# A change to a kernel

A Trainium2 kernel in raw Bass. Each change is traced through the code before it is run; then its result is given, and at the end why.

## The inputs

From the reference program:

~~~python
D_MODEL = 2048
BATCH = 1
SEQ = 256
DEPTH = 1
CHUNK = 64
SB_HEADS = 8
SB_HEAD_DIM = 128
SB_WIDTH = SB_HEADS * SB_HEAD_DIM
SB_QBLOCK = 128
HG_HEADS = 8
HG_KEY_DIM = 128
HG_VAL_DIM = 128
HG_WIDTH = HG_HEADS * HG_KEY_DIM
HG_VWIDTH = HG_HEADS * HG_VAL_DIM
RMS_EPS = 1e-6
PEER_HEADS = 8
PEER_HALF = 128
PEER_QDIM = 2 * PEER_HALF
N_KEYS = 128
N_EXPERTS = N_KEYS * N_KEYS
PEER_TOPK = 16
PEER_TOKBLOCK = 128
DEEPNORM_ALPHA = (2.0 * DEPTH) ** 0.25
DEEPNORM_BETA = (8.0 * DEPTH) ** -0.25
LN_EPS = 1e-5
IN_SIZES = (SB_WIDTH, SB_WIDTH, SB_WIDTH,
            HG_WIDTH, HG_WIDTH, HG_VWIDTH, HG_VWIDTH,
            D_MODEL, D_MODEL)
IN_OFFSETS = tuple(int(v) for v in np.cumsum(IN_SIZES)[:-1])
D_IN = int(sum(IN_SIZES))
kernel_name = "hybrid_sb_hgrn2_peer_deepnorm_block"
_drawn_inputs = setup_inputs
def setup_inputs(seed: int = 0) -> dict:
    key = jax.random.key(seed)
    ks = jax.random.split(key, 20)
    def nrm(k, shape, scale):
        return jax.random.normal(k, shape, jnp.float32) * scale
    L = DEPTH
    return {
        "x": nrm(ks[0], (BATCH, SEQ, D_MODEL), 1.0),
        "c": nrm(ks[1], (BATCH, D_MODEL), 1.0),
        "w_ada": nrm(ks[2], (L, D_MODEL, 6 * D_MODEL), 0.5 * D_MODEL ** -0.5),
        "b_ada": nrm(ks[3], (L, 6 * D_MODEL), 0.01),
        "w_in": nrm(ks[4], (L, D_MODEL, D_IN), D_MODEL ** -0.5),
        "hg_lb_logits": nrm(ks[5], (DEPTH + 1, HG_WIDTH), 0.1),
        "hg_norm_g": 1.0 + nrm(ks[6], (L, HG_VWIDTH), 0.02),
        "w_branch_a": nrm(ks[7], (L, SB_WIDTH, D_MODEL), SB_WIDTH ** -0.5),
        "w_branch_b": nrm(ks[8], (L, HG_VWIDTH, D_MODEL), HG_VWIDTH ** -0.5),
        "w_out": nrm(ks[9], (L, D_MODEL, D_MODEL), DEEPNORM_BETA * D_MODEL ** -0.5),
        "ln1_g": 1.0 + nrm(ks[10], (L, D_MODEL), 0.02),
        "ln1_b": nrm(ks[11], (L, D_MODEL), 0.02),
        "peer_wq": nrm(ks[12], (L, D_MODEL, PEER_HEADS * PEER_QDIM), D_MODEL ** -0.5),
        "peer_subkeys": nrm(ks[13], (L, PEER_HEADS, 2, N_KEYS, PEER_HALF), PEER_HALF ** -0.5),
        "peer_u": nrm(ks[14], (L, N_EXPERTS, D_MODEL), D_MODEL ** -0.5),
        "peer_v": nrm(ks[15], (L, N_EXPERTS, D_MODEL), DEEPNORM_BETA),
        "ln2_g": 1.0 + nrm(ks[16], (L, D_MODEL), 0.02),
        "ln2_b": nrm(ks[17], (L, D_MODEL), 0.02),
    }
def setup_inputs(seed=0):
    import zlib
    import numpy as np
    out = dict(_drawn_inputs(seed))
    spreads = {}
    factors = {'hg_norm_g': 3.181, 'ln2_g': 2.899, 'ln2_b': 2.826}
    for name, (base, spread) in spreads.items():
        noise = np.random.default_rng([zlib.crc32(name.encode()), seed]).standard_normal(out[name].shape)
        drawn = base * np.exp(spread * noise) if base else spread * noise
        out[name] = __import__('jax').numpy.asarray(drawn.astype(out[name].dtype))
    for name, factor in factors.items():
        out[name] = (out[name] * factor).astype(out[name].dtype)
    return out
~~~

## The kernel

This version passes the check below. Parts that the changes do not touch are left out, as marked.

~~~python
# ... lines 1 to 3 stand in the diff
import concourse.bass as bass
from concourse import mybir
F32 = mybir.dt.float32
U32 = mybir.dt.uint32
ALU = mybir.AluOpType
ACT = mybir.ActivationFunctionType
AX_X = mybir.AxisListType.X
ds = bass.ds
P = 128
TOKENS = 256
BLOCKS = TOKENS // P
D_MODEL = 2048
KT = D_MODEL // P
HEADS = 8
HEAD_DIM = 128
COLS = 256
PAIRS = HEADS * HEAD_DIM // COLS
CHUNK = KT * COLS
# ... lines 22 to 24 left out
TOPK = 16
SLOTS = HEADS * TOPK
N_KEYS = 128
U_RING, V_RING = 4, 6
DENSE = 32
FIRST_DENSE = N_KEYS - DENSE
GATHERED = FIRST_DENSE * N_KEYS
BATCH = 512 // DENSE
BATCHES = TOKENS // BATCH
MASKS = 8
QUADS = 4
# ... lines 36 to 44 left out
EARLY_STEPS = KT // 2
# ... lines 46 to 57 left out
C_BEFORE = C_LATER + P
C_LEVELS = C_BEFORE + 3 * P
# ... lines 60 to 69 left out
    before = c[:, C_BEFORE:C_LEVELS].reshape(P, 3, P)
# ... lines 71 to 84 left out
        self.engine, self.sem, self.base, self.n = engine, sem, 0, 0
    def step(self, instruction):
        instruction.then_inc(self.sem, 1)
        self.n += 1
    def settle(self):
        self.engine.wait_ge(*self.reached())
    def reached(self):
        return self.sem, self.base + self.n
    def link(self, instruction):
        self.step(instruction)
        self.settle()
    @contextmanager
    def loop(self, count, steps):
        before = self.base + self.n
        with self.engine.Fori(0, count) as i:
            self.base, self.n = i * steps + before, 0
            yield i
            assert self.n == steps, (self.n, steps)
        self.base, self.n = before + count * steps, 0
def block_kernel(nc, consts, x_rows, x_t, cond_cols, ada_early, ada_late, bias_cols, bias_late, w_early, weights, lb_logits, norm_gain,
                 ln_rows, subkeys_t, expert_u, expert_v, dense_u, x_mid, out):
    with ExitStack() as ctx:
        def sb(name, shape, dt=F32):
            return ctx.enter_context(nc.sbuf_tensor(name, shape, dt))
        def sem(name):
            return ctx.enter_context(nc.semaphore(name))
        from_one = []
        def sem1(name):
            from_one.append(sem(name))
            return from_one[-1]
        arena = sb("arena", [P, 7 * CHUNK])
# ... lines 116 to 120 left out
        h2_t = arena[:, 6 * CHUNK:7 * CHUNK].rearrange("p (k t) -> p k t", k=KT)
        ln1 = arena[:, 4 * CHUNK:5 * CHUNK].rearrange("p (a n) -> p a n", a=2)
        buf_a = sb("buf_a", [P, CHUNK])
        h_t = buf_a[:].rearrange("p (k t) -> p k t", k=KT)
        xr = buf_a[:].rearrange("p (b n) -> p b n", b=BLOCKS)
# ... lines 126 to 129 left out
        h2 = buf_b[:].rearrange("p (b n) -> p b n", b=BLOCKS)
# ... lines 131 to 135 left out
        row = D_MODEL
# ... lines 137 to 144 stand in the diff
        cst = sb("cst", [P, C_END])
        ident, ones = cst[:, C_IDENT:C_ONES], cst[:, C_ONES:C_LATER]
        later = cst[:, C_LATER:C_BEFORE]
        before = cst[:, C_BEFORE:C_LEVELS]
# ... lines 149 to 172 left out
        gates = mod_rows[:, spare:spare + BLOCKS * SLOTS].rearrange("p (b s) -> p b s", b=BLOCKS)
# ... lines 174 to 178 left out
        work = sb("work", [P, WORK])
        at = [0]
        def part(n):
            at[0] += n
            assert at[0] <= WORK, at[0]
            return work[:, at[0] - n:at[0]]
# ... lines 185 to 200 left out
        sk = part(2048).rearrange("p (c n) -> p c n", c=2 * HEADS)
        pq_t = [part(512) for _ in range(2)]
        out_term = pq_t[0].rearrange("p (b n) -> p b n", b=BLOCKS)
        rest = part(256).rearrange("p (c n) -> p c n", c=2)
        cand = part(256).rearrange("p (a c) -> p a c", a=TOPK)
# ... lines 206 to 212 stand in the diff
        pos = sb("pos", [P, TOPK], U32)
        hilo = sb("hilo", [P, 2, TOPK], U32)
        expert = sb("expert", [P, BLOCKS, SLOTS], U32)
        late = pq_t[0][:, 0:256].rearrange("p (c n) -> p c n", c=2)
        act, gel, wgt = part(TOPK), part(TOPK), part(TOPK)
        wgt_q = part(TOPK)
# ... lines 219 to 224 stand in the diff
        s_const, s_x, s_cols = sem("const_loaded"), sem("x_loaded"), sem("cols_loaded")
        s_bias = sem("late_bias_loaded")
        loaded = [sem(f"slot{s}_loaded") for s in range(4)]
        used = [sem1(f"slot{s}_used") for s in range(4)]
        ada_loaded = [sem(f"ada{s}_loaded") for s in range(2)]
        ada_used = [sem1(f"ada{s}_used") for s in range(2)]
        dve_step, act_step = sem("vector_steps"), sem("scalar_steps")
        early_loaded = [sem(f"early{s}_loaded") for s in range(2)]
        early_used = [sem1(f"early{s}_used") for s in range(2)]
# ... lines 234 to 240 left out
        s_hq, s_hv, s_eg, s_g, s_x3 = sem("hq_ready"), sem("hv_ready"), sem("g_exp"), sem1("g_ready"), sem("factors")
        s_lv, s_lvr, s_sc = sem("level_products"), sem("levels_read"), sem1("hgrn_scores")
        s_cr, s_crr, s_o, s_rs = sem("cross_products"), sem("cross_ready"), sem("o_products"), sem("rstd_ready")
        s_on, s_tr, s_bt = sem("o_normed"), sem("o_transposed"), sem1("hgrn_ready")
        s_ea, s_eb, s_a, s_am, s_bm = sem1("ga_exp"), sem1("gb_exp"), sem("branch_a"), sem1("a_merged"), sem1("b_merged")
        s_mm, s_row, s_mg = sem("mod_row_products"), sem1("mod_rows_ready"), sem1("merged_ready")
        s_xr, s_ln, s_sk = sem("x_rows_loaded"), [sem("ln1_loaded"), sem("ln2_loaded")], sem("subkeys_loaded")
        s_cen = sem("rows_read")
        s_x1, s_mid, s_xq = sem("x_mid_ready"), sem("x_mid_stored"), sem("x_quads_loaded")
# ... lines 250 to 263 stand in the diff
        v_used = [sem1(f"v{s}_used") for s in range(V_RING)]
        s_gel, s_wgt, s_out = sem("gelu_ready"), sem("spread_weights_ready"), sem("out_stored")
        block = ctx.enter_context(nc.Block())
        halves = [slice(0, D_MODEL // 2), slice(D_MODEL // 2, D_MODEL)]
        def wait_alone(engine, sem, value):
            engine.wait_ge(sem, value)
            engine.nop(nofuse=True)
        F_ATTN = (4, 4, 4, 4)
        F_HGRN = tuple(n + m * 2 for n, m in zip(F_ATTN, (1, 1, 1, 0)))
        F_GATE = tuple(n + PAIRS for n in F_HGRN)
# ... lines 274 to 294 stand in the diff
            sp.dma_start(cols[:, 128:160], bias_cols).then_inc(s_cols, 16)
            sp.dma_start(logits, lb_logits).then_inc(s_cols, 16)
            sp.dma_start(norm_col, norm_gain).then_inc(s_cols, 16)
            for g in range(EARLY_STEPS):
                for a in range(2):
                    n = 2 * g + a
                    s = n % 4
                    sp.wait_ge(used[s], 1 + n // 4)
                    sp.dma_start(arena[:, s * CHUNK:(s + 1) * CHUNK], ada_early[n * P:(n + 1) * P, :]).then_inc(loaded[s], 16)
# ... lines 304 to 350 left out
        def _(pool):
# ... lines 352 to 368 left out
            def gather_row(table, indices, n, e, slots, row_used, row_loaded):
                row = n * TOPK + e
# ... lines 371 to 373 left out
                pool.indirect_dma_start(slots[row % ring], None, table,
                                        bass.IndirectOffsetOnAxis(ap=indices[:, n // HEADS, column:column + 1], axis=0),
                                        bounds_check=GATHERED - 1, oob_is_err=False)\
                    .then_inc(row_loaded[row % ring], 16)
            def gather_u(n, e):
                gather_row(expert_u, expert, n, e, u_slot, u_used, u_loaded)
            def gather_v(n, e):
                gather_row(expert_v, expert_q, n, e, v_slot, v_used, v_loaded)
            for b in range(BLOCKS):
                pool.wait_ge(s_x1, b + 1)
                pool.dma_start(x_mid[b * P:(b + 1) * P, :], xr[:, b]).then_inc(s_mid, 16)
# ... lines 385 to 402 stand in the diff
        def _(act_e):
# ... lines 404 to 406 left out
            run(cond_sig, cond_in, ACT.Exp, scale=-1.0).then_inc(s_sig, 1)
            act_e.wait_ge(s_cond, 1)
            run(logits, logits, ACT.Exp).then_inc(s_sig, 1)
# ... lines 410 to 489 left out
            for b in range(BLOCKS):
                act_e.wait_ge(s_std, b + 1)
                me.link(run(ln_log[b], ln_mv[b][:, 0:1], ACT.Copy, scale=-1.0))
# ... lines 493 to 510 stand in the diff
            def rstd_of_groups(turn, first, last):
                act_e.wait_ge(s_spread, turn + 1)
# ... lines 513 to 520 stand in the diff
                run(row_t[:, t], ps[:, 6, 0:P], ACT.Copy)
                run(col_t[:, t], ps[:, 6, P:2 * P], ACT.Copy)
                run(minus_col_t[:, t], ps[:, 6, P:2 * P], ACT.Copy, scale=-1.0)
                run(gate_t[:, t], ps[:, 6, 2 * P:3 * P], ACT.Copy)
                run(minus_gate_t[:, t], ps[:, 6, 2 * P:3 * P], ACT.Copy, scale=-1.0).then_inc(s_slot, 1)
            def mask_cols(t):
                if t >= MASKS:
                    act_e.wait_ge(s_gmm, t - MASKS + 1)
                act_e.wait_ge(s_slot, t // P + 1)
# ... lines 530 to 557 stand in the diff
                rstd_of_groups(1 + g, QUADS + g, QUADS + g + 1)
        LEVEL_BANKS = (3, 5, 0, 3)
        @block.tensor
        def _(pe):
            mm = nc.tensor.matmul
            def project_t(bank, slot, rhs, tiles=KT, first=0, halves=range(2)):
                for c in halves:
                    for k in range(tiles):
                        last = mm(ps[:, bank, c * TOKENS:(c + 1) * TOKENS], ring[slot][:, first + k, c * P:(c + 1) * P],
                                  rhs[:, k, :], start=(k == 0), stop=(k == tiles - 1))
                return last
# ... lines 569 to 575 left out
            for g in range(EARLY_STEPS):
# ... lines 577 to 581 left out
                for k in range(2):
                    pe.wait_ge(s_h, 2 * g + k + 1)
                    for c in range(EARLY_TILES):
                        first, end = g == 0 and k == 0, g == EARLY_STEPS - 1 and k == 1
# ... lines 586 to 717 left out
            for i in range(2):
                for s in range(4):
# ... lines 720 to 722 left out
                    project_rows(s, s, merged_t).then_inc(used[s], 1)
                    if i == 0:
                        spread_mod_rows(((4, 5, 6), (7, 8), (9, 10), (11, 12))[s])
            for b in range(BLOCKS):
                pe.wait_ge(s_h2, b + 1)
                for g in range(4):
                    if b:
                        pe.wait_ge(s_h2t, (b - 1) * 4 + g + 1)
                    for k in range(4):
                        last = nc.tensor.transpose(ps[:, 4 + g, k * P:(k + 1) * P], h2[:, b, (4 * g + k) * P:(4 * g + k + 1) * P], ident)
# ... lines 733 to 751 stand in the diff
                pe.wait_ge(v_loaded[row % V_RING], 16 * (row // V_RING + 1))
                for j in range(QUADS):
                    last = mm(ps[j * GROUP:(j + 1) * GROUP, n // HEADS * QUADS + g, :], spread_w[n % 2][:, e, :],
                              v_slot[row % V_RING][:, j * QCOLS:(j + 1) * QCOLS],
                              start=n % HEADS == 0 and e % QUADS == 0, stop=False, skip_group_check=True)
                last.then_inc(v_used[row % V_RING], 1)
            def mean_of_quads(turn, groups, column, source, ready, done):
                pe.wait_ge(ready, turn + 1)
                for a in groups:
                    last = mm(ps[:, a, column:column + 1], mean_quads, source[:, a:a + 1], start=True, stop=True, skip_group_check=True)
                last.then_inc(done, 1)
            def means(turn, groups):
# ... lines 764 to 771 stand in the diff
                    pe.wait_ge(dense_loaded[a % 2], 16 * (a // 2 + 1))
                    if a > 1:
                        pe.wait_ge(s_dact, a - 1)
                tile = dense_slot[a % 2].rearrange("p (k j) -> p k j", k=KT)
                for k in range(4 * q, 4 * q + 4):
                    last = mm(ps[:, 4 + a % 2, 0:TOKENS], tile[:, k, :], h2_t[:, k, :], start=k == 0, stop=k == KT - 1)
                if q == 3:
                    last.then_inc(dense_used[a % 2], 1)
# ... lines 780 to 792 left out
            def transpose_choice(b):
# ... lines 794 to 797 left out
                nc.tensor.transpose(ps[:, 6, 2 * P:3 * P], gates[:, b, :], ident).then_inc(s_tok, 1)
            def spread_gates(t):
                i = t // BATCH
                if t % BATCH == 0:
                    pe.wait_ge(s_rowm, i + 1)
                    if i > 1:
                        pe.wait_ge(s_dw, i - 1)
                if t % 2 == 0:
                    pe.wait_ge(s_col, t // 2 + 1)
                else:
# ... lines 808 to 815 stand in the diff
                    pe.wait_ge(s_gt, BLOCKS * HEADS)
                    for b in range(BLOCKS):
                        transpose_choice(b)
# ... lines 819 to 825 stand in the diff
                    for t in TOKENS_AT.get((n, e), ()):
# ... lines 827 to 835 stand in the diff
                    if n == BLOCKS * HEADS and e >= QUADS and e % QUADS == 3:
# ... lines 837 to 840 left out
        def _(dve):
# ... lines 842 to 859 left out
            for g in range(EARLY_STEPS):
# ... lines 861 to 863 left out
                for a in range(2):
# ... lines 865 to 868 left out
                    for r in range(KT // 2):
                        factor = cond[:, a * KT // 2 + r:a * KT // 2 + r + 1]
                        if a == 0 and r == 0:
                            row = v.tensor_scalar(total, tile[:, r], factor, None, ALU.mult)
# ... lines 873 to 1042 left out
            for b in range(BLOCKS):
                dve.wait_ge(s_xn, b + 1)
                me.link(v.tensor_tensor(xr[:, b], xr[:, b], ln1[:, 0], ALU.mult))
                v.tensor_tensor(xr[:, b], xr[:, b], ln1[:, 1], ALU.add).then_inc(s_x1, 1)
# ... lines 1047 to 1052 left out
            def strike(values, indices, source, reduced):
                for j in range(len(source)):
# ... lines 1055 to 1083 stand in the diff
                wait_alone(dve, *me.reached())
                pairs, pairs_left = [cand.rearrange("p a c -> p (a c)")], [onehot[:, 0:256]]
                best8([best], pairs)
# ... lines 1087 to 1093 stand in the diff
                me.link(v.tensor_tensor(onehot.rearrange("p (k a) -> p k a", a=TOPK), spread(hilo_f, 2 * TOPK),
                                        iota.unsqueeze(1).to_broadcast([P, 2 * TOPK, TOPK]), ALU.is_equal))
                yield
                for c in range(2):
# ... lines 1098 to 1114 stand in the diff
                row = n * TOPK + e
                s = row % U_RING
                if row:
                    dve.wait_ge(u_used[(row - 1) % U_RING], 2 + (row - 1) // U_RING)
                dve.wait_ge(u_loaded[s], 16 * (row // U_RING + 1))
                v.tensor_tensor_reduce(out=products[n > 0], in0=u_slot[s], in1=h2[:, n // HEADS], scale=1.0, scalar=0.0,
                                       op0=ALU.mult, op1=ALU.add, accum_out=act[:, e:e + 1]).then_inc(u_used[s], 1)
            def to_quads(target, source):
                for k in range(QUADS):
                    for g in range(QUADS):
                        last = v.tensor_copy(target(k, g), source(k, g))
# ... lines 1126 to 1128 left out
            def experts_to_quads(b, heads):
                grouped = expert_q[:, b, :].rearrange("p (h g q) -> p h g q", h=HEADS, g=QUADS)
                by_slot = expert[:, b, :].rearrange("p (h k q) -> p h k q", h=HEADS, k=QUADS)
                to_quads(lambda k, g: grouped[k * GROUP:(k + 1) * GROUP, heads, g, :],
                         lambda k, g: by_slot[g * GROUP:(g + 1) * GROUP, heads, k, :]).then_inc(s_exq, 1)
            def weigh(n):
                dve.wait_ge(s_gel, n + 1)
                h = n % HEADS
                me.link(v.tensor_tensor(wgt, gel, gates_left[:, n // HEADS, h * TOPK:(h + 1) * TOPK], ALU.mult))
                me.link(to_quads(lambda k, g: wgt_q[k * GROUP:(k + 1) * GROUP, g * QUADS:(g + 1) * QUADS],
                                 lambda k, g: wgt[g * GROUP:(g + 1) * GROUP, k * QUADS:(k + 1) * QUADS]))
                if n > 1:
                    row = (n - 1) * TOPK - 1
                    dve.wait_ge(v_used[row % V_RING], 2 + row // V_RING)
                v.tensor_tensor(spread_w[n % 2], same_token.unsqueeze(1).to_broadcast([P, TOPK, GROUP]),
                                wgt_q.unsqueeze(2).to_broadcast([P, TOPK, GROUP]), ALU.mult).then_inc(s_wgt, 1)
                dve.wait_ge(s_wgt, n + 1)
            def add_to_rows(turn, groups):
                dve.wait_ge(s_xq, 16 * QUADS)
                dve.wait_ge(s_dv, 1)
                for a in groups:
                    b, g = a // QUADS, a % QUADS
                    row = (b * HEADS + HEADS - 1) * TOPK + (g + 1) * QUADS - 1
# ... lines 1152 to 1160 left out
            def squares_about_mean(turn, groups):
                own = slice(groups[0], groups[-1] + 1)
# ... lines 1163 to 1175 left out
            def block0_rows():
                yield from add_to_rows(0, range(QUADS))
# ... lines 1178 to 1204 stand in the diff
                    dve.wait_ge(s_gmm, (i - 1) * BATCH)
                v.tensor_tensor(row_mask[i % 2], keys[:, FIRST_DENSE:N_KEYS].unsqueeze(1).to_broadcast([P, BATCH, DENSE]),
                                row_t[:, i * BATCH:(i + 1) * BATCH].unsqueeze(2).to_broadcast([P, BATCH, DENSE]), ALU.is_equal).then_inc(s_rowm, 1)
            def mask_cols(t):
                if t >= MASKS:
                    dve.wait_ge(s_gmm, t - MASKS + 1)
# ... lines 1211 to 1270 stand in the diff
                squares_about_mean(1 + g, [QUADS + g])
# ... lines 1272 to 1321 left out
~~~

## The check

Each version is built for the chip and then run in the instruction-level simulator with its race detector on. The run must end, and the outputs must be finite and agree with the reference within bounds. A version can fail by a data race, a semaphore race, a deadlock, NaN or inf, wrong values, a read of memory that it has not written, or a refusal by the build. The simulator fills memory that was never written with NaN and refuses most reads of bytes that still belong to an earlier tile. The race detector takes semaphore waits and drains, with what follows from them, as order. Queue order serves between TensorE's matmuls and transposes, except in the row-tile case below; on another engine it does not order a compute instruction's write after an earlier compute instruction's read, whatever the distance. It also counts as data races, when nothing orders them, two engines on one PSUM bank and 32-partition quadrant, reads included; two matmuls from different row tiles of one tiling mode into one bank and quadrant; and two Pool instructions in which different Q7 cores both read or both write the same 16 partitions, the cores being counted from each operand's start partition. A wait on an engine's compute instruction covers its earlier compute instructions. Most reads of SBUF or PSUM bytes last written under another tensor's name are refused, padding included.

## Change 1, to the kernel above

~~~diff
--- before.py
+++ after.py
@@ -1,3 +1,4 @@
+import itertools
 import math
 from contextlib import ExitStack, contextmanager
 import numpy as np
@@ -137,8 +138,9 @@
         u_slot = [arena[:, s * row:(s + 1) * row] for s in (4, 5, 6, 7)]
         v_slot = [arena[:, s * row:(s + 1) * row] for s in (8, 9, 10, 11)] + [shift2, scale2]
         dense_slot = [arena[:, s * row:(s + 1) * row] for s in (2, 3)]
-        dense_act = [buf_a[:].rearrange("p (a t) -> p a t", t=TOKENS), arena[:, 0:CHUNK].rearrange("p (a t) -> p a t", t=TOKENS)]
+        dense_act = [arena[:, 0:CHUNK].rearrange("p (a t) -> p a t", t=TOKENS), buf_a[:].rearrange("p (a t) -> p a t", t=TOKENS)]
         late_scores = gate1.rearrange("p (c n) -> p c n", c=2 * HEADS)
+        kept_scores = [xr[:, 0].rearrange("p (c n) -> p c n", c=2 * HEADS), late_scores]
         col_mask = gate1[:, 0:MASKS * N_KEYS].rearrange("p (r n) -> p r n", r=MASKS)
         row_mask = [gate1[:, MASKS * N_KEYS + n * 512:MASKS * N_KEYS + (n + 1) * 512].rearrange("p (t a) -> p t a", t=BATCH) for n in range(2)]
         ln2q = gate1[:, 0:2 * QCOLS].rearrange("p (a c) -> p a c", a=2)
@@ -206,7 +208,7 @@
         onehot = part(512)
         top_v = part(32).rearrange("p (c k) -> p c k", c=2)
         top_if = part(32).rearrange("p (c k) -> p c k", c=2)
-        best, soft = part(TOPK), part(TOPK)
+        best = part(TOPK)
         hilo_f, expert_f = part(32), part(32)
         soft_sum = part(1)
         top_i = sb("top_i", [P, 2, TOPK], U32)
@@ -219,6 +221,7 @@
         gates_left = part(BLOCKS * SLOTS).rearrange("p (b s) -> p b s", b=BLOCKS)
         col_t = part(TOKENS)
         distance = [pq_t[1][:, n * N_KEYS:(n + 1) * N_KEYS] for n in range(2)]
+        raw_act = [pq_t[0][:, n * TOKENS:(n + 1) * TOKENS] for n in range(2)]
         products = [xr[:, 1], sk.rearrange("p c n -> p (c n)")]
         expert_q = sb("expert_q", [P, BLOCKS, SLOTS], U32)
         ps = ctx.enter_context(nc.psum_tensor("ps", [P, 8, 512], F32))
@@ -250,14 +253,14 @@
         s_mean, s_avg, s_dev, s_spread = sem("quad_means"), sem("row_means"), sem("quad_variances"), sem("row_variances")
         s_y, s_var, s_std, s_xn, s_fin = sem1("out_added"), sem("ln_var"), sem("ln_rstd"), sem("x_normed"), sem("rows_final")
         s_h2, s_h2p, s_h2t = sem("h2_ready"), sem("h2_transposed"), sem("h2t_ready")
-        s_pq, s_ks, s_top, s_late = sem("pq_ready"), sem("key_scores"), sem1("scores_read"), sem1("late_scores_kept")
+        s_pq, s_ks, s_kept = sem("pq_ready"), sem("key_scores"), sem("scores_kept")
         s_sd, s_se, s_ex, s_gt = sem("soft_in"), sem("soft_exp"), sem("experts_ready"), sem("gates_ready")
         s_exq = sem("experts_in_quads")
         dense_loaded = [sem(f"dense{s}_loaded") for s in range(2)]
         dense_used = [sem1(f"dense{s}_used") for s in range(2)]
         s_dact, s_tok, s_slot = sem("dense_act_ready"), sem("choice_transposed"), sem("choice_by_slot")
         s_col, s_colv, s_rowm, s_gmm, s_dw = sem("col_masks_act"), sem("col_masks_dve"), sem("row_masks"), sem("gate_products"), sem("dense_weights")
-        s_dv = sem("dense_v_added")
+        s_dv, s_raw = sem("dense_v_added"), sem1("raw_act_used")
         u_loaded = [sem(f"u{s}_loaded") for s in range(U_RING)]
         u_used = [sem1(f"u{s}_used") for s in range(U_RING)]
         v_loaded = [sem(f"v{s}_loaded") for s in range(V_RING)]
@@ -274,21 +277,38 @@
         F_OUT = tuple(n + m * GATES for n, m in zip(F_GATE, (1, 1, 1, 0)))
         F_QUERY = tuple(n + 2 for n in F_OUT)
         F_END = tuple(n + m * 4 for n, m in zip(F_QUERY, (1, 1, 0, 0)))
-        EARLY_DENSE = 4
-        FIRST_MASKS = 6
-        late_steps = [(n, e) for n in range(1, 6) for e in range(1, TOPK, 2)]
-        dense_steps = [(n, e) for n in range(1, 6) for e in range(TOPK)]
+        FIRST_MASKS = 5
+        FIRST_BESIDE = 7
+        choice_steps = [(n, e) for n in range(0, 5) for e in range(TOPK) if e % 4 < 3]
+        dense_steps = [(n, e) for n in range(1, HEADS + 1) for e in range(TOPK)][FIRST_BESIDE + 1:-4]
         mask_steps = [(n, e) for n in range(FIRST_MASKS, HEADS + 1) for e in range(TOPK)]
-        v_steps = [(n, e) for n in range(HEADS + 2, 2 * HEADS - 1) for e in range(TOPK)]
-        def shares(steps, first, last):
-            count = last - first
-            return {step: range(first + i * count // len(steps), first + (i + 1) * count // len(steps)) for i, step in enumerate(steps)}
-        DENSE_U_AT = shares(dense_steps, 4 * EARLY_DENSE, 4 * DENSE)
-        DENSE_V_AT = shares(v_steps, 0, 4 * DENSE)
-        TOKENS_AT = {(FIRST_MASKS + t * 3 // BATCH // TOPK, t * 3 // BATCH % TOPK): [] for t in range(TOKENS)}
-        for t in range(TOKENS):
-            TOKENS_AT[FIRST_MASKS + t * 3 // BATCH // TOPK, t * 3 // BATCH % TOPK].append(t)
-        SOFT_AT = {late_steps[5 * h + 3]: [h] for h in range(HEADS)}
+        v_steps = [(n, e) for n in range(HEADS + 2, HEADS + 6) for e in range(TOPK)]
+        def shares(steps, count):
+            return {step: range(i * count // len(steps), (i + 1) * count // len(steps)) for i, step in enumerate(steps)}
+        DENSE_U_AT = shares(dense_steps, 4 * DENSE)
+        DENSE_V_AT = shares(v_steps, 4 * DENSE)
+        TOKENS_AT = shares(mask_steps, TOKENS)
+        SOFT_AT = {choice_steps[4 * k - 2]: k for k in range(6, BLOCKS * HEADS)}
+        ACT_DELAY, MIX_DELAY = 2, 6
+        row_order = [(n, e) for n in range(BLOCKS * HEADS) for e in range(TOPK)]
+        GELU_AT, MIXED_AT, DONE_TOKENS = {}, {}, {}
+        for step, pieces in DENSE_U_AT.items():
+            for i in pieces:
+                if i % 4 == 3:
+                    GELU_AT.setdefault(row_order[min(row_order.index(step) + ACT_DELAY, row_order.index((HEADS, TOPK - 1)))], []).append(i // 4)
+        mixed = done = 0
+        WEIGH_AT, DONE_TILES = {}, {}
+        for step in row_order[:row_order.index((HEADS, TOPK - 1)) + 1]:
+            if step in mask_steps and mask_steps.index(step) >= MIX_DELAY and mask_steps.index(step) % 4 == MIX_DELAY % 4:
+                WEIGH_AT[step] = mixed
+                DONE_TILES[mixed] = done
+                mixed += 1
+            for a in GELU_AT.get(step, ()):
+                MIXED_AT.setdefault(step, []).append(a)
+                DONE_TOKENS[a] = mixed * BATCH
+                done += 1
+        DONE_TILES[mixed] = done
+        assert done == DENSE and mixed == BATCHES - 1, (done, mixed)
         @block.sync
         def _(sp):
             sp.dma_start(cols[:, 0:16], cond_cols).then_inc(s_cols, 16)
@@ -385,18 +405,19 @@
             wait_alone(pool, s_ex, 1)
             for e in range(TOPK):
                 gather_u(0, e)
-                if e == U_RING:
-                    wait_alone(pool, s_exq, 1)
-                if e >= U_RING and e % 2:
-                    gather_v(0, (e - U_RING) // 2)
+            wait_alone(pool, s_exq, 1)
+            for e in range(V_RING):
+                gather_v(0, e)
             for n in range(1, BLOCKS * HEADS):
                 wait_alone(pool, s_ex, n + 1)
                 for e in range(TOPK):
                     gather_u(n, e)
-                    if e == 0 and n in (2, HEADS + 1):
-                        wait_alone(pool, s_exq, 2 + n // HEADS)
-                    if n > 1 or e >= (TOPK - U_RING) // 2:
+                    if e == 0 and n in (2, 5, HEADS + 1):
+                        wait_alone(pool, s_exq, (2, 5, HEADS + 1).index(n) + 2)
+                    if n > 1:
                         gather_v(n - 1, e)
+                    elif e + V_RING < TOPK:
+                        gather_v(0, e + V_RING)
             for e in range(TOPK):
                 gather_v(BLOCKS * HEADS - 1, e)
         @block.scalar
@@ -493,18 +514,10 @@
                 me.link(run(ln_log[b], ln_log[b], ACT.Copy, scale=ln_rstd[b]))
                 act_e.wait_ge(s_cen, b + 1)
                 run(xr[:, b], xr[:, b], ACT.Identity, bias=ln_log[b], scale=ln_rstd[b]).then_inc(s_xn, 1)
-            with me.loop(2, 0) as i:
-                for s in range(4):
-                    act_e.wait_ge(used[s % 2], i * 2 + (1 + F_QUERY[s % 2] + s // 2 + 1))
-                    run(pq_t[s % 2], ps[:, s % 2, :], ACT.Copy).then_inc(s_pq, 1)
-                    act_e.wait_ge(s_ks, i * 4 + (s + 1))
-                    run(late_scores[:, ds((i * 4 + s) * 2, 2), :], ps[:, 4 + s % 2, 0:256].rearrange("p (c n) -> p c n", c=2), ACT.Copy)\
-                        .then_inc(s_late, 1)
-                    act_e.wait_ge(s_sd, i * 4 + (s + 1))
-                    run(soft, soft, ACT.Exp).then_inc(s_se, 1)
-            def soft_exp(n):
-                act_e.wait_ge(s_sd, n)
-                run(soft, soft, ACT.Exp).then_inc(s_se, 1)
+            def soft_exp(k):
+                own = gates[:, k // HEADS, k % HEADS * TOPK:(k % HEADS + 1) * TOPK]
+                act_e.wait_ge(s_sd, k + 1)
+                run(own, own, ACT.Exp).then_inc(s_se, 1)
             def gelu(n):
                 act_e.wait_ge(u_used[U_RING - 1], n * (TOPK // U_RING) + (1 + TOPK // U_RING))
                 run(gel, act, ACT.Gelu).then_inc(s_gel, 1)
@@ -513,8 +526,19 @@
                 me.link(run(q_log[:, first:last], ps[:, first:last, 1], ACT.Ln, bias=ln_eps))
                 run(q_rstd[:, first:last], q_log[:, first:last], ACT.Exp, scale=-0.5).then_inc(s_std, 1)
             def dense_gelu(a):
+                done = DONE_TOKENS[a]
                 act_e.wait_ge(dense_used[a % 2], 2 + a // 2)
-                run(dense_act[a // 16][:, a % 16, :], ps[:, 4 + a % 2, 0:TOKENS], ACT.Gelu).then_inc(s_dact, 1)
+                if a == 16:
+                    act_e.wait_ge(s_ex, HEADS)
+                if done < TOKENS:
+                    last = run(dense_act[a // 16][:, a % 16, done:TOKENS], ps[:, 4 + a % 2, done:TOKENS], ACT.Gelu)
+                if done:
+                    if done < TOKENS:
+                        me.step(last)
+                    earlier = sum(DONE_TOKENS[x] > 0 for x in range(a - 1))
+                    act_e.wait_ge(s_raw, 1 + earlier)
+                    last = run(raw_act[a % 2][:, 0:done], ps[:, 4 + a % 2, 0:done], ACT.Gelu)
+                last.then_inc(s_dact, 1)
             def choice_by_slot(b):
                 t = slice(b * P, (b + 1) * P)
                 act_e.wait_ge(s_tok, b + 1)
@@ -530,28 +554,38 @@
                 me.link(run(distance[t // 2 % 2], keys, ACT.Abs, bias=minus_col_t[:, t:t + 1]))
                 run(col_mask[:, t % MASKS], distance[t // 2 % 2], ACT.Relu, bias=gate_t[:, t:t + 1], scale=minus_gate_t[:, t:t + 1])\
                     .then_inc(s_col, 1)
-            for n in range(BLOCKS * HEADS):
+            act_e.wait_ge(s_mid, 16 * BLOCKS)
+            for h in range(HEADS):
+                s = h % 2
+                act_e.wait_ge(used[s], 1 + F_QUERY[s] + h // 2 + 1)
+                run(pq_t[s], ps[:, 6 + s, :], ACT.Copy).then_inc(s_pq, 1)
+                act_e.wait_ge(s_ks, h + 1)
+                for b in range(BLOCKS):
+                    last = run(kept_scores[b][:, 2 * h:2 * h + 2, :],
+                               ps[:, 4 + b, s * 2 * N_KEYS:(s + 1) * 2 * N_KEYS].rearrange("p (c n) -> p c n", c=2), ACT.Copy)
+                last.then_inc(s_kept, 1)
+                for k in ([0], [], [1], [2], [], [3], [4], [5])[h]:
+                    soft_exp(k)
+                if h == 4:
+                    gelu(0)
+            for n in range(1, BLOCKS * HEADS):
                 for e in range(TOPK):
-                    for h in SOFT_AT.get((n, e), ()):
+                    if (n, e) in SOFT_AT:
                         nc.scalar.preload_act_table_set("natural_log_exp_and_others")
-                        soft_exp(HEADS + h + 1)
+                        soft_exp(SOFT_AT[n, e])
                         nc.scalar.preload_act_table_set("gelu_and_others")
                     if n == FIRST_MASKS and e == 0:
                         for b in range(BLOCKS):
                             choice_by_slot(b)
-                    for a in DENSE_U_AT.get((n, e), ()):
-                        if a % 4 == 3:
-                            dense_gelu(a // 4)
+                    for a in GELU_AT.get((n, e), ()):
+                        dense_gelu(a)
                     for t in TOKENS_AT.get((n, e), ()):
                         if t % 2 == 0:
                             mask_cols(t)
-                    if n == BLOCKS * HEADS - 1 and e == 13:
+                    if n == BLOCKS * HEADS - 1 and e == 6:
                         nc.scalar.preload_act_table_set("natural_log_exp_and_others")
                         rstd_of_groups(0, 0, QUADS)
                         nc.scalar.preload_act_table_set("gelu_and_others")
-                if n == 0:
-                    for a in range(EARLY_DENSE):
-                        dense_gelu(a)
                 gelu(n)
             nc.scalar.preload_act_table_set("natural_log_exp_and_others")
             for g in range(QUADS):
@@ -733,19 +767,6 @@
                     last.then_inc(s_h2p, 1)
             pe.wait_ge(s_h2t, 4 * BLOCKS)
             pe.wait_ge(s_sk, 16)
-            with pe.Fori(0, 2) as i:
-                for s in range(4):
-                    pe.wait_ge(loaded[s % 2], i * 32 + (F_QUERY[s % 2] + s // 2 + 1) * 16)
-                    project_t(s % 2, s % 2, h2_t).then_inc(used[s % 2], 1)
-                    pe.wait_ge(s_pq, i * 4 + (s + 1))
-                    pe.wait_ge(s_top, i * 4 + (1 + max(s - 1, 0)))
-                    pe.wait_ge(s_late, i * 4 + (1 + max(s - 1, 0)))
-                    for b in range(BLOCKS):
-                        for c in range(2):
-                            last = mm(ps[:, 2 + 2 * b + s % 2, c * P:(c + 1) * P],
-                                      pq_t[s % 2][:, c * TOKENS + b * P:c * TOKENS + (b + 1) * P],
-                                      sk[:, ds((i * 4 + s) * 2 + c, 1), :].rearrange("p a n -> p (a n)"), start=True, stop=True)
-                    last.then_inc(s_ks, 1)
             def weigh_row(n, e):
                 row = n * TOPK + e
                 g = e // QUADS
@@ -764,8 +785,6 @@
                 mean_of_quads(turn, groups, 0, q_mv[:, :, 0], s_mean, s_avg)
             def variances(turn, groups):
                 mean_of_quads(turn, groups, 1, q_dev, s_dev, s_spread)
-            pe.wait_ge(s_top, 1 + HEADS)
-            pe.wait_ge(s_late, 1 + HEADS)
             def dense_u_piece(i):
                 a, q = i // 4, i % 4
                 if q == 0:
@@ -808,8 +827,26 @@
                     pe.wait_ge(s_colv, t // 2 + 1)
                 mm(ps[:, 6 + i % 2, t % BATCH * DENSE:(t % BATCH + 1) * DENSE], col_mask[:, t % MASKS], row_mask[i % 2][:, t % BATCH, :],
                    start=True, stop=True, skip_group_check=True).then_inc(s_gmm, 1)
-            for i in range(4 * EARLY_DENSE):
-                dense_u_piece(i)
+            for h in range(HEADS):
+                s = h % 2
+                pe.wait_ge(loaded[s], (F_QUERY[s] + h // 2 + 1) * 16)
+                project_t(6 + s, s, h2_t).then_inc(used[s], 1)
+                pe.wait_ge(s_pq, h + 1)
+                if h > 1:
+                    pe.wait_ge(s_kept, h - 1)
+                for b in range(BLOCKS):
+                    for c in range(2):
+                        last = mm(ps[:, 4 + b, (2 * s + c) * N_KEYS:(2 * s + c + 1) * N_KEYS],
+                                  pq_t[s][:, c * TOKENS + b * P:c * TOKENS + (b + 1) * P], sk[:, 2 * h + c, :], start=True, stop=True)
+                last.then_inc(s_ks, 1)
+                if h == 5:
+                    pe.wait_ge(s_wgt, 1)
+                    for e in range(0, 3):
+                        weigh_row(0, e)
+                if h == 6:
+                    for e in range(3, FIRST_BESIDE):
+                        weigh_row(0, e)
+            pe.wait_ge(s_kept, HEADS)
             for n in range(1, BLOCKS * HEADS + 1):
                 pe.wait_ge(s_wgt, n)
                 if n == FIRST_MASKS:
@@ -819,7 +856,7 @@
                     pe.wait_ge(s_slot, BLOCKS)
                 if n == HEADS + 1:
                     pe.wait_ge(s_dw, BATCHES)
-                for e in range(TOPK):
+                for e in range(FIRST_BESIDE if n == 1 else 0, TOPK):
                     weigh_row(n - 1, e)
                     for i in DENSE_U_AT.get((n, e), ()):
                         dense_u_piece(i)
@@ -827,9 +864,9 @@
                         spread_gates(t)
                     for i in DENSE_V_AT.get((n, e), ()):
                         dense_v_piece(i)
-                    if n == BLOCKS * HEADS - 1 and e == 6:
+                    if n == BLOCKS * HEADS - 2 and e == 13:
                         means(0, range(QUADS))
-                    if n == BLOCKS * HEADS - 1 and e == 12:
+                    if n == BLOCKS * HEADS - 1 and e == 4:
                         variances(0, range(QUADS))
                     if n == BLOCKS * HEADS and e >= QUADS and e % QUADS == 1:
                         means(e // QUADS, [QUADS + e // QUADS - 1])
@@ -1055,29 +1092,22 @@
                     me.step(v.max_index(indices[j][:, 0:8], values[j][:, 0:8], source[j]))
                     me.step(v.match_replace(reduced[j], values[j][:, 0:8], source[j], LOWEST))
                 wait_alone(dve, *me.reached())
-            def next8(values, indices, reduced, scores_read=None):
+            def next8(values, indices, reduced):
                 for value, left in zip(values, reduced):
                     me.step(v.max(value[:, 8:16], left))
                 wait_alone(dve, *me.reached())
                 for j in range(len(reduced)):
-                    last = v.max_index(indices[j][:, 8:16], values[j][:, 8:16], reduced[j])
-                    if j < len(reduced) - 1 or scores_read is None:
-                        me.step(last)
-                if scores_read is None:
-                    me.settle()
-                else:
-                    last.then_inc(scores_read[0], 1)
-                    me.settle()
-                    dve.wait_ge(*scores_read)
-            def choice(b, h, source, scores_ready=None, scores_read=None):
-                n = b * HEADS + h
-                if scores_ready is not None:
-                    wait_alone(dve, *scores_ready)
+                    me.step(v.max_index(indices[j][:, 8:16], values[j][:, 8:16], reduced[j]))
+                me.settle()
+            def choice(k):
+                b, h = k // HEADS, k % HEADS
+                own = slice(h * TOPK, (h + 1) * TOPK)
+                wait_alone(dve, s_kept, h + 1)
                 values, indices = [top_v[:, c] for c in range(2)], [top_i[:, c] for c in range(2)]
-                left = [rest[:, c] for c in range(2)]
+                source, left = [kept_scores[b][:, 2 * h + c, :] for c in range(2)], [rest[:, c] for c in range(2)]
                 best8(values, source)
                 strike(values, indices, source, left)
-                next8(values, indices, left, scores_read)
+                next8(values, indices, left)
                 yield
                 me.step(v.tensor_copy(top_if, top_i[:]))
                 me.step(v.tensor_tensor(cand, spread(top_v[:, 0], TOPK), top_v[:, 1].unsqueeze(1).to_broadcast([P, TOPK, TOPK]), ALU.add))
@@ -1087,7 +1117,7 @@
                 strike([best], [pos[:]], pairs, pairs_left)
                 yield
                 next8([best], [pos[:]], pairs_left)
-                v.tensor_scalar(soft, best, best[:, 0:1], None, ALU.subtract).then_inc(s_sd, 1)
+                v.tensor_scalar(gates[:, b, own], best, best[:, 0:1], None, ALU.subtract).then_inc(s_sd, 1)
                 me.step(v.tensor_scalar(hilo[:, 0], pos[:], 4, None, ALU.logical_shift_right))
                 me.link(v.tensor_scalar(hilo[:, 1], pos[:], 15, None, ALU.bitwise_and))
                 me.link(v.tensor_copy(hilo_f, hilo[:].rearrange("p c k -> p (c k)")))
@@ -1098,17 +1128,18 @@
                     half = onehot[:, c * 256:(c + 1) * 256].rearrange("p (k a) -> p k a", a=TOPK)
                     me.step(v.tensor_tensor(half, half, top_if[:, c].unsqueeze(1).to_broadcast([P, TOPK, TOPK]), ALU.mult))
                 me.settle()
-                own = slice(h * TOPK, (h + 1) * TOPK)
                 me.link(v.tensor_reduce(halves_of[:, :, b, own], onehot.rearrange("p (c k a) -> p c k a", c=2, a=TOPK), AX_X, ALU.add))
                 me.link(v.scalar_tensor_tensor(out=expert_f[:, 0:TOPK], in0=halves_of[:, 0, b, own], scalar=float(N_KEYS),
                                                in1=halves_of[:, 1, b, own], op0=ALU.mult, op1=ALU.add))
-                v.tensor_copy(expert[:, b, h * TOPK:(h + 1) * TOPK], expert_f[:, 0:TOPK]).then_inc(s_ex, 1)
-                yield
-                dve.wait_ge(s_se, n + 1)
-                me.link(v.tensor_reduce(soft_sum, soft, AX_X, ALU.add))
+                v.tensor_copy(expert[:, b, own], expert_f[:, 0:TOPK]).then_inc(s_ex, 1)
+            def normed_gates(k):
+                b, h = k // HEADS, k % HEADS
+                own = slice(h * TOPK, (h + 1) * TOPK)
+                dve.wait_ge(s_se, k + 1)
+                me.link(v.tensor_reduce(soft_sum, gates[:, b, own], AX_X, ALU.add))
                 me.link(v.reciprocal(soft_sum, soft_sum))
-                v.tensor_scalar(gates[:, b, h * TOPK:(h + 1) * TOPK], soft, soft_sum, None, ALU.mult).then_inc(s_gt, 1)
-                dve.wait_ge(s_gt, n + 1)
+                v.tensor_scalar(gates[:, b, own], gates[:, b, own], soft_sum, None, ALU.mult).then_inc(s_gt, 1)
+                dve.wait_ge(s_gt, k + 1)
                 me.link(v.scalar_tensor_tensor(out=gates_left[:, b, own], in0=halves_of[:, 0, b, own], scalar=float(FIRST_DENSE),
                                                in1=gates[:, b, own], op0=ALU.is_lt, op1=ALU.mult))
             def reduce_row(n, e):
@@ -1178,27 +1209,21 @@
                 for _ in range(4):
                     yield
                 squares_about_mean(0, range(QUADS))
-                for _ in range(5):
+                for _ in range(4):
                     yield
                 for g in range(QUADS):
                     finish_group(0, g)
                     yield
-            ROWS_IN_QUERY = (0, 2, 2, 2, 2, 2, 3, 3)
-            row = 0
-            for h in range(HEADS):
-                for _ in choice(0, h, [ps[:, 2 + h % 2, c * P:(c + 1) * P] for c in range(2)], (s_ks, h + 1), (s_top, h + 2)):
-                    pass
-                if h == 0:
-                    dve.wait_ge(s_ex, 1)
-                    experts_to_quads(0, slice(0, 1))
-                if h == 1:
-                    dve.wait_ge(s_mid, 16 * BLOCKS)
-                for _ in range(ROWS_IN_QUERY[h]):
-                    reduce_row(0, row)
-                    row += 1
-            dve.wait_ge(s_ex, HEADS)
-            experts_to_quads(0, slice(1, HEADS))
-            weigh(0)
+            def choices():
+                for k in range(BLOCKS * HEADS):
+                    for piece, _ in enumerate(itertools.chain(choice(k), [None])):
+                        if piece == 1 and k:
+                            normed_gates(k - 1)
+                        if piece == 3 and k in QUADS_AFTER:
+                            dve.wait_ge(s_ex, k + 1)
+                            experts_to_quads(*QUADS_AFTER[k])
+                        yield
+                normed_gates(BLOCKS * HEADS - 1)
             def mask_rows(i):
                 dve.wait_ge(s_slot, BLOCKS)
                 if i > 1:
@@ -1211,60 +1236,60 @@
                 dve.wait_ge(s_slot, t // P + 1)
                 v.tensor_scalar(col_mask[:, t % MASKS], keys, col_t[:, t:t + 1], gate_t[:, t:t + 1], ALU.is_equal, ALU.mult).then_inc(s_colv, 1)
             def weigh_dense(i):
-                dve.wait_ge(s_dact, DENSE)
+                done = DONE_TILES[i]
+                dve.wait_ge(s_dact, done)
                 dve.wait_ge(s_gmm, (i + 1) * BATCH)
                 spread_gates = ps[:, 6 + i % 2, :].rearrange("p (t a) -> p a t", t=BATCH)
-                for r in range(DENSE // 16):
-                    own = dense_act[r][:, :, i * BATCH:(i + 1) * BATCH]
-                    last = v.tensor_tensor(own, own, spread_gates[:, r * 16:(r + 1) * 16, :], ALU.mult)
-                    if r < DENSE // 16 - 1:
+                parts = [(r, 16 * r, min(16 * r + 16, done)) for r in range(2) if done > 16 * r]
+                parts += [(r, max(16 * r, done), 16 * r + 16) for r in range(2) if done < 16 * r + 16]
+                for r, first, end in parts:
+                    own = dense_act[r][:, first - 16 * r:end - 16 * r, i * BATCH:(i + 1) * BATCH]
+                    if end <= done:
+                        last = v.tensor_tensor(own, own, spread_gates[:, first:end, :], ALU.mult)
+                    else:
+                        last = v.tensor_copy(own, spread_gates[:, first:end, :])
+                    if (r, first, end) != parts[-1]:
                         me.step(last)
                 last.then_inc(s_dw, 1)
-            def late_choices():
-                before = None
-                for h in range(HEADS):
-                    pieces = choice(1, h, [late_scores[:, h * 2 + c, :] for c in range(2)])
-                    for _ in range(2):
-                        next(pieces)
-                        if before is not None:
-                            next(before, None)
-                            before = None
-                        yield
-                    for _ in range(2):
-                        next(pieces)
-                        yield
-                    yield
-                    before = pieces
-                next(before, None)
-            late = late_choices()
+            def mix(a):
+                done = DONE_TOKENS[a]
+                if done:
+                    own = dense_act[a // 16][:, a % 16, 0:done]
+                    dve.wait_ge(s_dact, a + 1)
+                    dve.wait_ge(s_dw, done // BATCH)
+                    v.tensor_tensor(own, own, raw_act[a % 2][:, 0:done], ALU.mult).then_inc(s_raw, 1)
+            QUADS_AFTER = {0: (0, slice(0, 1)), 3: (0, slice(1, 4)), HEADS - 1: (0, slice(4, HEADS)), 2 * HEADS - 1: (1, slice(0, HEADS))}
+            picks = choices()
+            for _ in range(4):
+                next(picks)
+            dve.wait_ge(s_mid, 16 * BLOCKS)
             block0 = block0_rows()
-            for n in range(1, BLOCKS * HEADS):
+            for n in range(BLOCKS * HEADS):
                 for e in range(TOPK):
                     reduce_row(n, e)
-                    if (n, e) in late_steps:
-                        next(late, None)
+                    if (n, e) in choice_steps:
+                        next(picks, None)
                     if (n, e) in mask_steps:
                         step = mask_steps.index((n, e))
-                        if step % 3 == 0:
-                            mask_rows(step // 3)
-                        for t in TOKENS_AT.get((n, e), ()):
+                        if step % 4 == 0:
+                            mask_rows(step // 4)
+                        for t in TOKENS_AT[n, e]:
                             if t % 2:
                                 mask_cols(t)
-                        if step >= 5 and step % 3 == 2:
-                            weigh_dense(step // 3 - 1)
-                    if n == BLOCKS * HEADS - 1:
+                    if (n, e) in WEIGH_AT:
+                        weigh_dense(WEIGH_AT[n, e])
+                    for a in MIXED_AT.get((n, e), ()):
+                        mix(a)
+                    if (n, e) >= (BLOCKS * HEADS - 2, 4) and e % 2 == 0:
                         next(block0, None)
-                if n == 5:
-                    for _ in late:
+                if n == FIRST_MASKS - 1:
+                    for _ in picks:
                         pass
-                    dve.wait_ge(s_ex, BLOCKS * HEADS)
-                    experts_to_quads(1, slice(0, HEADS))
                 if n == HEADS:
                     weigh_dense(BATCHES - 1)
-                if n == BLOCKS * HEADS - 1:
-                    for _ in block0:
-                        pass
                 weigh(n)
+            for _ in block0:
+                pass
             for g in range(QUADS):
                 for _ in add_to_rows(1 + g, [QUADS + g]):
                     pass
~~~

### Trace

1. Hunks in order.
 - `import itertools`.
 - `dense_act` swaps its halves: arena columns 0:4096, then `buf_a`. `kept_scores` is new, in `xr[:, 0]` and `gate1`.
 - `soft` goes.
 - `raw_act` is new, in `pq_t[0]`. `products` stays a context line.
 - `s_top`, `s_late` become `s_kept`; `s_raw` is new.
 - New schedules: `choice_steps`, `dense_steps`, `SOFT_AT`, `GELU_AT`, `WEIGH_AT`, `MIXED_AT`.
 - Pool: new order of `gather_v` and of the `s_exq` waits.
 - ACT: the query loop becomes eight unrolled heads with `soft_exp` and `gelu(0)` inside; `dense_gelu` splits its output.
 - PE: the query loop moves to banks 6, 7 (projection) and 4, 5 (scores), with seven `weigh_row` calls inside it.
 - DVE: `choice(k)`, `normed_gates`, `mix`, `choices()`; the main loop starts at n = 0.

2. `kept_scores[0]` lies in `xr[:, 0]`, the source of the Pool DMA to `x_mid`. Can ACT overwrite it too soon? `act_e.wait_ge(s_mid, 16 * BLOCKS)` stands before the head loop, and DVE has the same wait before it writes `products[0] = xr[:, 1]`. That is closed by those waits.

3. PSUM in the head loop. PE writes head h into `ps[:, 4 + b, ...]` while ACT may still read head h-1 from the same bank, since `pe.wait_ge(s_kept, h - 1)` covers only heads up to h-2. But PE also waits `s_pq` to h+1, and ACT's copy for h follows its kept copies for h-1 in its queue; a wait on that instruction covers the earlier ones. Head 1 at h = 1 is covered likewise. Banks 6 and 7 alternate: the projection for h reuses the bank of h-2, whose copy PE waited for. No collision.

4. `pq_t[s]`: ACT overwrites head h-2's queries after `act_e.wait_ge(s_ks, h - 1)` of the earlier trip. That is ordered.

5. Count of `choices()`. `choice` yields three times, and `[None]` adds one: four pieces per k, 64 for 16 choices. Four are taken before the row loop, and `choice_steps` has 5 x 12 = 60. The 65th advance, with `normed_gates(15)`, comes from `for _ in picks` at n = 4. By the end of n = 0, 16 pieces are gone, so choices 0 to 3 are complete.

6. `SOFT_AT` against DVE. `s_sd` for k is raised in piece 2, advance 4k+3, which is `choice_steps[4k-2]`. For k = 6 that is index 22, step (1,13), and ACT's loop starts at n = 1. The head loop takes k = 0 to 5. For k = 4, index 14 is step (1,2); for k = 5, index 18 is step (1,8). So ACT at h = 6 blocks in `soft_exp(4)` until DVE has reached row (1,2). Could this deadlock?
 - Row (1,2) needs u row 18, which Pool issues after `gather_v(0, 6)` and `gather_v(0, 7)`. Those reuse v slots 0 and 1, freed by `weigh_row(0, 0)` and `weigh_row(0, 1)` at PE's h == 5. (The wait inside `gather_row` is left out; this supposes it waits for the slot.)
 - PE at h = 5 needs `s_pq` 6 and `s_wgt` 1. `s_wgt` needs `gelu(0)`, which ACT runs at h == 4. Both come.
 - Row (1,8) needs `gather_v(0, 13)`, thus row 7, weighed after `pe.wait_ge(s_kept, HEADS)`. ACT raises `s_kept` 8 before `soft_exp(5)`.
 No cycle appears here.

7. That early progress of DVE raises a question: what do the rows of n = 1 write? `out=products[n > 0]`, and `products = [xr[:, 1], sk.rearrange("p c n -> p (c n)")]`. For n = 1 the scratch output is `sk`, all 2048 columns. `sk` holds the subkeys, which PE reads in `sk[:, 2 * h + c, :]` until h = 7. In the earlier version all eight heads had been scored before n = 1. Is that still so?
 - DVE comes to row (1,0) after `weigh(0)`, which waits `s_gel` to 1. ACT raises it in `if h == 4: gelu(0)`, when only heads 0 to 4 are known to be scored.
 - The choices run during n = 0 wait for `s_kept` no higher than 4.
 - `u_loaded[0]` for row 16: Pool calls `gather_u(1, 0)` after `wait_alone(pool, s_ex, 2)`, before any `gather_v` that needs a PE slot release past the first six. Nothing there waits for PE's heads 5 to 7.
 - `u_used[(row - 1) % U_RING]` is DVE's own semaphore.
 So row (1,0) overwrites `sk` with no wait on `s_ks` 6, 7 or 8, nor on `s_kept` 6 or more.

8. The other direction: is PE's read at h = 6 held behind or ahead of that write? PE at h = 5 waits `s_wgt` to 1, raised in `weigh(0)`, before row (1,0). At h = 6 it waits `loaded[0]`, `s_pq` 7 and `s_kept` 5. ACT gives `s_pq` 7 after `soft_exp(3)`, that is after `s_sd` 4, raised by choice 3 within n = 0. None of these comes from row (1,0) or later. PE's matmuls on `sk[:, 12]` and `sk[:, 13]` and DVE's `tensor_tensor_reduce` into all of `sk` are unordered: a read and a write of the same SBUF bytes on two engines. The Trainium skill's architecture page says the engines run in parallel and synchronise only through semaphores, so queue positions give no help.

9. At h = 7 it is worse. ACT's `pq_t` copy for h = 7 follows `soft_exp(4)`, which waits `s_sd` 5, raised at step (1,2). So PE's h = 7 scores always read `sk` after rows (1,0) to (1,2) have replaced it with u*h2 products: heads 7 of both blocks get wrong scores on every schedule. Rows (1,3) and on are again unordered with these reads, since row (1,3) needs only row 19, behind `weigh_row(0, 2)` at h == 5.

10. The remaining places, briefly. `raw_act` in `pq_t[0]` is written by `dense_gelu` after the scores, and its reuse waits `s_raw`. `out_term`, also in `pq_t[0]`, is used only in the output projection, before the query heads. `dense_act[0]` lies in ring slot 0, whose last query read is h = 6, before the dense products that ACT waits for. `dense_gelu(16)` waits `s_ex` 8 before it writes over `kept_scores[0]`. These do not come before the finding.

11. Weighing. The build has no operand that looks refused, and no cycle was found. The moved start of n = 1 lets DVE's scratch destroy the subkeys during the last query heads. This gives an unordered write and read at h = 6 on every schedule, besides wrong scores for h = 7. The race detector meets the unordered pair while the run goes on, ahead of the comparison of outputs. The forecast is a data race on `sk`, with wrong values as the second form of the same fault.

Verdict before the run: it fails with a data race (chance of passing: 4 in 100).

### Result

The version failed with a data race.

~~~text
RaceCondition: Single-core race (core 0)
WRITE(work) without proper synchronization with prior op READ(work) which is PE instruction #2439, but this WRITE is only synchronized with PE instructions through #2404.
Prior Instruction I-5796 :  PE Matmult out=[dt.float32@ps_set+2816:[[4096, 128], [1, 128]]] in=[dt.float32@work_set+1280:[[4864, 128], [1, 128]], dt.float32@work_set+2688:[[4864, 128], [1, 128]]] start_tensor_calc=True stop_tensor_calc=True tile_size=(128, 128) tile_position=(0, 0) 
Current Instruction I-10468 : DVE TENSOR_TENSOR_REDUCE wait:S[u0_loaded]>=80 out=[dt.float32@work_set:[[4864, 128], [1, 2048]], dt.float32@work_set+4241:[[4864, 128], [1, 1]]] in=[dt.float32@arena_set+8192:[[28672, 128], [1, 2048]], dt.float32@buf_b_set:[[4096, 128], [1, 2048]], 0, 1] isa_opcode=174 verify=True op_name=TENSOR_TENSOR_REDUCE rd1_en=True subdim=0 shape=CustomDveShape.TTSS imm2=0.0 row=1 perf_max=0 stateful=False 
~~~

## Trying a fix

Step 7 found it. `u0_loaded` >= 80 is row 16, (1, 0); `work_set` is all of `sk`. PE #2439 reads `work_set+1280`, `sk[:, 10]`, for head 5, block 1. The scratch must avoid `sk` through n = 1; `xr[:, 1]` is still free then.

~~~diff
--- before.py
+++ after.py
@@ -1149,5 +1149,5 @@
                     dve.wait_ge(u_used[(row - 1) % U_RING], 2 + (row - 1) // U_RING)
                 dve.wait_ge(u_loaded[s], 16 * (row // U_RING + 1))
-                v.tensor_tensor_reduce(out=products[n > 0], in0=u_slot[s], in1=h2[:, n // HEADS], scale=1.0, scalar=0.0,
+                v.tensor_tensor_reduce(out=products[n > 1], in0=u_slot[s], in1=h2[:, n // HEADS], scale=1.0, scalar=0.0,
                                        op0=ALU.mult, op1=ALU.add, accum_out=act[:, e:e + 1]).then_inc(u_used[s], 1)
             def to_quads(target, source):
~~~

Row (2, 0) follows `weigh(1)`, which waits for `gelu(1)`; ACT runs that after its wait for `s_ks` 8, so all reads of `sk` are ordered. `xr[:, 1]` was stored before `s_mid` 32, and the dense work enters `buf_a` only around n = 5, with `dense_gelu(16)` behind `s_ex` 8. Consecutive rows keep their `u_used` waits. The remaining risk is another fault in the new schedules, hidden so far, chiefly in the split dense activations. Chance of passing: 82 in 100.

The patched version passed the check.

The run confirms the finding on `sk`: with `n > 1` the check passes, though the patched version was not run on a chip. The patch cures the fault, adds no wait and keeps the early start of n = 1. The try's "must avoid `sk` through n = 1" is stricter than needed if `gather_row` waits for the slot, as step 6 supposes: row (1,8) then already comes behind head 7's scores, so, with no wait added, rows (1,0) to (1,7) are the ones that must keep off `sk`. The cause's "`work_set` is all of `sk`" is loose to the point of error: `sk` is its first 2048 columns. A wait for `s_kept` 8 before row (1,0) would deadlock, since ACT's head 7 needs `s_sd` 5 from step (1,2).

## Why change 1 failed

Engines are ordered only by semaphores; the Trainium skill's architecture page says so. Before the change DVE ran `choice(0, h, ...)` for all eight heads before `weigh(0)`, and so had waited `s_ks` to 8 before it wrote `sk`. After it, row (1,0) comes behind `gelu(0)`, which proves `s_ks` only to 5. A chip is harmed: head 7 must read overwritten subkeys (not run).

The trace in hindsight. Step 7 decided it: "overwrites `sk` with no wait on `s_ks` 6, 7 or 8". The reported pair is `s_ks` 6, head 5. Steps 8, 9 and 11 speak of heads 6 and 7, which are exposed as well, but they pass over the head that the message names.

Recounted: 64 pieces, 60 choice steps, steps (1,2), (1,8) and (1,13), `s_pq` 7, `s_kept` 5. These stand. Step 9 goes too far in "Rows (1,3) and on": by step 6, row (1,8) comes behind the weighing of row 7, which PE does after all of head 7's scores, so only rows (1,3) to (1,7) are unordered with those reads.

Step 6 leaned on left-out lines of `gather_row`, as do step 9's claim on row (1,3) and the bound at row (1,8) above, and step 10 on unseen uses of `out_term`. The second fault, wrong scores for head 7, follows from the code (not run); the patched version lacks it, since DVE first writes `sk` at row (2,0), after `weigh(1)`. Its pass agrees with step 6's finding of no deadlock in the simulator.

To carry over. When work is moved so that a later phase starts before an earlier one has ended, check each write of the later phase, scratch outputs included, that lands on bytes which the earlier one reads or writes, and find the wait, direct or through other engines, that now proves the last such access.
